# A change to a kernel

A Trainium2 kernel in Tile for eight cores. Each change is traced through the code before it is run; then its result is given, and at the end why.

## The inputs

From the reference program:

~~~python
D_MODEL = 1024
BATCH = 1
SEQ = 256
DEPTH = 2
D_MIX = D_MODEL
CONV_CH = D_MIX // 2
SGU_CH = D_MIX - CONV_CH
CONV_GROUPS = 8
SGU_HEADS = 4
SGU_HEAD_DIM = SGU_CH // SGU_HEADS
CONV_WIDTH = 31
CHUNK = 128
D_IN = 2 * CONV_CH + 2 * SGU_CH
D_FF = 2816
N_EXPERTS = 8
TOP_K = 2
N_DENSE = (DEPTH + 1) // 2
N_MOE = DEPTH // 2
EPS = 1e-6
kernel_name = "hybrid_conv_gmlp_moe_block"
_drawn_inputs = setup_float32
def setup_float32(seed: int = 0) -> dict:
    key = jax.random.key(0)
    ks = jax.random.split(key, 24)
    nrm = lambda k, shp, s: jax.random.normal(k, shp, jnp.float32) * s
    L = DEPTH
    return {
        "x": nrm(ks[0], (BATCH, SEQ, D_MODEL), 1.0),
        "norm_mix": 1.0 + nrm(ks[1], (L, D_MODEL), 0.05),
        "w_in": nrm(ks[2], (L, D_MODEL, D_IN), D_MODEL ** -0.5),
        "conv_w": nrm(ks[3], (L, CONV_WIDTH, 1, CONV_CH), CONV_WIDTH ** -0.5),
        "conv_b": nrm(ks[4], (L, CONV_CH), 0.02),
        "conv_ng": 1.0 + nrm(ks[5], (L, CONV_CH), 0.05),
        "conv_nb": nrm(ks[6], (L, CONV_CH), 0.02),
        "sgu_ng": 1.0 + nrm(ks[7], (L, SGU_CH), 0.05),
        "sgu_nb": nrm(ks[8], (L, SGU_CH), 0.02),
        "sgu_w": nrm(ks[9], (L, SGU_HEADS, CHUNK, CHUNK), CHUNK ** -0.5),
        "sgu_b": 1.0 + nrm(ks[10], (L, SGU_HEADS, CHUNK), 0.1),
        "w_out": nrm(ks[11], (L, D_MIX, D_MODEL), D_MIX ** -0.5),
        "norm_ffn": 1.0 + nrm(ks[12], (L, D_MODEL), 0.05),
        "ffn_wg": nrm(ks[13], (N_DENSE, D_MODEL, D_FF), D_MODEL ** -0.5),
        "ffn_wu": nrm(ks[14], (N_DENSE, D_MODEL, D_FF), D_MODEL ** -0.5),
        "ffn_wd": nrm(ks[15], (N_DENSE, D_FF, D_MODEL), D_FF ** -0.5),
        "moe_router": nrm(ks[16], (N_MOE, D_MODEL, N_EXPERTS), D_MODEL ** -0.5),
        "moe_wg": nrm(ks[17], (N_MOE, N_EXPERTS, D_MODEL, D_FF), D_MODEL ** -0.5),
        "moe_wu": nrm(ks[18], (N_MOE, N_EXPERTS, D_MODEL, D_FF), D_MODEL ** -0.5),
        "moe_wd": nrm(ks[19], (N_MOE, N_EXPERTS, D_FF, D_MODEL), D_FF ** -0.5),
        "norm_final": 1.0 + nrm(ks[20], (D_MODEL,), 0.05),
    }
def setup_float32(seed=0):
    import zlib
    import numpy as np
    out = dict(_drawn_inputs(seed))
    spreads = {}
    factors = {'conv_nb': 3.632, 'sgu_nb': 3.929}
    for name, (base, spread) in spreads.items():
        noise = np.random.default_rng([zlib.crc32(name.encode()), seed]).standard_normal(out[name].shape)
        drawn = base * np.exp(spread * noise) if base else spread * noise
        out[name] = __import__('jax').numpy.asarray(drawn.astype(out[name].dtype))
    for name, factor in factors.items():
        out[name] = (out[name] * factor).astype(out[name].dtype)
    return out
def setup_inputs():
    return {k: jnp.asarray(v).astype(jnp.bfloat16) for k, v in setup_float32(0).items()}
~~~

## The kernel

This version passes the check below. Parts that the changes do not touch are left out, as marked.

~~~python
import numpy as np
import concourse.bass as bass
from concourse import mybir
from concourse.masks import make_identity, make_upper_triangular
BF = mybir.dt.bfloat16
F32 = mybir.dt.float32
I32 = mybir.dt.int32
U32 = mybir.dt.uint32
AF = mybir.ActivationFunctionType
OP = mybir.AluOpType
G = [list(range(8))]
EPS = 1e-6
def input_shard_spec():
    c = ("core_a", "core_b", "hbm")
    p = ("core_a", "core_b")
    return {
        "conv_w": (None, None, None, c),
        "conv_b": (None, c),
        "conv_ng": (None, c),
        "conv_nb": (None, c),
        "sgu_ng": (None, c),
        "sgu_nb": (None, c),
# ... lines 23 to 31 left out
def kernel(tc, ins, outs):
    nc = tc.nc
    E = mybir.EngineType
    with tc.manual_schedule(engines={E.PE, E.Activation, E.DVE, E.SP}):
        _body(tc, ins, outs)
def _body(tc, ins, outs):
    nc = tc.nc
    ET = mybir.EngineType
    sy, ac, ve, pe, gp = nc.sync, nc.scalar, nc.vector, nc.tensor, nc.gpsimd
    with tc.sbuf_pool(name="const", bufs=1) as cp, tc.sbuf_pool(name="wk", bufs=1) as wk, \
            tc.sbuf_pool(name="wt", bufs=1) as wt, tc.psum_pool(name="ps", bufs=4) as pp, tc.psum_pool(name="pg", bufs=1) as gpool:
        def ps(dt=F32):
            n = 512 if dt == F32 else 1024
            return pp.tile([128, n], dt, name="b")
        gbk = [gpool.tile([128, 512], F32, name=f"g{j}") for j in range(4)]
        gps = [gbk[j // 2][:, (j % 2) * 256:(j % 2) * 256 + 256] for j in range(8)]
        xin = wk.tile([128, 2, 1024], BF, name="xin", tag="A")
        for c in range(2):
# ... lines 50 to 54 left out
        def gate(d, after):
            tc.add_manual_dep(d.ins, after.ins.name, mybir.DependencyInfo(mybir.DependencyClass.Sync, mybir.DependencyReason.DATA), reason="pace")
        def load_win(l, after=None, v=None):
            src = ins["w_in"][l].rearrange("(k p) e -> p k e", p=128)
            if not v:
                win.append(wt.tile([128, 8, 320], BF, name=f"win{l}", tag="win"))
            w = win[l]
            parts = ((128, pid * 64 + 512, 64), (0, pid * 64, 64), (64, pid * 64 + 1024, 64), (192, (pid // 2) * 128 + 1536, 128))
            for lo, col, m in parts if v is None else parts[3:] if v else parts[:3]:
                d = sy.dma_start(out=w[:, :, lo:lo + m], in_=src[:, :, bass.ds(col, m)])
                if after is not None:
                    gate(d, after)
                    after = None
        def load_wou(l, after=None):
            wo = wt.tile([128, 1024], BF, name=f"wou{l}", tag="wou")
            wou.append(wo)
            d = sy.dma_start(out=wo[0:64, :], in_=ins["w_out"][l][bass.ds(pid * 64, 64), :])
            if after is not None:
                gate(d, after)
            sy.dma_start(out=wo[64:128, :], in_=ins["w_out"][l][bass.ds(pid * 64 + 512, 64), :])
        load_win(0)
        pv = wk.tile([64, 128], BF, name="pv", tag="nsq")
        ve.memset(pv[:], 0.0)
        pw = wk.tile([64, 128], BF, name="pw", tag="nh0")
        ve.memset(pw[:], 0.0)
        dmy = cp.tile([128, 8], F32, name="dmy")
        ve.memset(dmy[:], 1.0)
        epst = cp.tile([128, 1], F32, name="epst")
        ve.memset(epst[:], EPS)
        cwv = ins["conv_w"][:].rearrange("l j o c -> l j (o c)")
        pn = wk.tile([16, 128], BF, name="pn", tag="mcs")
        ac.dma_start(out=pn[:], in_=ins["norm_mix"][:].rearrange("l (k p) -> (l k) p", p=128))
        ac.activation(dmy[:, 0:1], dmy[:, 1:2], AF.Abs_reciprocal_sqrt)
        ac.dma_start(out=pv[32:63, 0:64], in_=cwv[0])
        ac.dma_start(out=pv[32:47, 64:128], in_=cwv[0, 16:31])
        ac.dma_start(out=pv[16:18, 0:64], in_=ins["conv_b"][:])
        sgw = wk.tile([128, 2, 128], BF, name="sgw")
        sgb = wk.tile([1, 2, 128], BF, name="sgb")
        snb = wk.tile([128, 2, 64], BF, name="snb")
        xow = [wk.tile([32, 512], BF, name=f"xow{x}", tag=f"pay{x}") for x in range(2)]
        rtr = wk.tile([8, 128, 8], BF, name="rtr", tag="ag1A")
        wg0 = wt.tile([128, 8, 352], BF, name="wg0", tag="wg0")
        wu0 = wt.tile([128, 8, 352], BF, name="wu0", tag="wu0")
        wd0 = wt.tile([128, 3, 1024], BF, name="wd0", tag="wd0")
# ... lines 99 to 117 left out
        sy.dma_start(out=wd0[0:96, 2, :], in_=ins["ffn_wd"][0][256:352])
        mwg, mwu, mwd = [], [], [[], []]
        for e in range(2):
            mwg.append(wt.tile([128, 8, 1408], BF, name=f"mwg{e}"))
            mwu.append(wt.tile([128, 8, 1408], BF, name=f"mwu{e}"))
        for q in range(4):
            mwd[0].append(wt.tile([128, 3, 1024], BF, name=f"mwd0_{q}"))
        idn = cp.tile([128, 128], BF, name="idn")
        make_identity(nc, idn[:])
        one = cp.tile([128, 128], BF, name="one")
        gp.memset(one[:], 1.0)
        idf = cp.tile([128, 128], F32, name="idf")
        make_identity(nc, idf[:])
        onef = cp.tile([128, 128], F32, name="onef")
        gp.memset(onef[:], 1.0)
        cpad = wk.tile([128, 286], BF, name="cpad")
        gp.memset(cpad[:], 0.0)
        cen = cp.tile([128, 64], F32, name="cen")
        gp.memset(cen[:], -0.5 / 64)
        for h in range(2):
            gp.affine_select(out=cen[64 * h:64 * h + 64, :], in_=cen[64 * h:64 * h + 64, :], compare_op=OP.not_equal,
                             fill=0.5 - 0.5 / 64, base=0, pattern=[[-1, 64]], channel_multiplier=1)
        o64 = cp.tile([64, 64], BF, name="o64")
        gp.memset(o64[:], 1.0 / 64)
        om = cp.tile([128, 128], BF, name="om")
        gp.memset(om[:], 1.0 / 1024)
        upi = cp.tile([128, 128], BF, name="upi")
        make_upper_triangular(nc, upi[:], 1.0, diag=True)
        ups = cp.tile([128, 128], BF, name="ups")
        make_upper_triangular(nc, ups[:], 1.0, diag=False)
        iot = cp.tile([128, 256], BF, name="iot")
        gp.iota(iot[:], pattern=[[1, 256]], base=0, channel_multiplier=0, allow_small_or_imprecise_dtypes=True)
        io8 = cp.tile([32, 8], F32, name="io8")
        gp.iota(io8[:], pattern=[[1, 8]], base=0, channel_multiplier=0, allow_small_or_imprecise_dtypes=True)
        cnti = cp.tile([1, 4], I32, name="cnti")
        def table(f):
            ac.activation(dmy[:, 0:1], dmy[:, 1:2], f)
        def warm(n, bank=0):
            for _ in range(n):
                pe.matmul(gps[bank].rearrange("p (a b) -> p a b", a=2), lhsT=idn[:],
                          rhs=idn[:].unsqueeze(1).broadcast_to([128, 2, 128]), start=True, stop=True)
        moe_q = []
        wgs, wus, wds = ins["moe_wg"][0], ins["moe_wu"][0], ins["moe_wd"][0]
        for e in range(2):
            hv = [(0, 704), (704, 1408)]
            order = [(k, h) for k in range(8) for h in hv] if e == 0 else [(k, h) for h in hv for k in range(8)]
            for k, (c0, c1) in order:
                moe_q.append((0.546, mwg[e][:, k, c0:c1], wgs[e][k * 128:(k + 1) * 128, c0:c1]))
                moe_q.append((0.546, mwu[e][:, k, c0:c1], wus[e][k * 128:(k + 1) * 128, c0:c1]))
            for c in ((0, 1024),) if e == 0 else ((0, 768), (768, 1024)):
                st = 3 if c[0] else 1
                for q in range(0, 11, st):
                    n = min(st, 11 - q)
                    moe_q.append((0.794 * n * (c[1] - c[0]) / 1024, (e, q, c), wds[e][q * 128:(q + n) * 128, c[0]:c[1]].rearrange("(k p) d -> p k d", p=128)))
        def feed(t, after=None):
            first = True
            while moe_q and t >= 0.2:
                cost, dst, src = moe_q.pop(0)
                n = src.shape[-1]
                m = min(n, int(t / cost * n) // 64 * 64)
                if m < n:
                    if m < 256 or n - m < 256:
                        moe_q.insert(0, (cost, dst, src))
                        break
                    if isinstance(dst, tuple):
                        e, q, c = dst
                        rest, dst = (e, q, (c[0] + m, c[1])), (e, q, (c[0], c[0] + m))
                    else:
                        rest, dst = dst[:, m:n], dst[:, 0:m]
                    cut = (slice(None),) * (len(src.shape) - 1)
                    moe_q.insert(0, (cost * (n - m) / n, rest, src[cut + (slice(m, n),)]))
                    cost, src = cost * m / n, src[cut + (slice(0, m),)]
                t -= cost
                if isinstance(dst, tuple):
                    e, q, c = dst
                    if e == 1 and q // 3 >= len(mwd[1]):
                        mwd[1].append(wt.tile([128, 3, 1024], BF, name=f"mwd1_{q // 3}", tag=("wg0", "wu0", "wd0", "mwd1_3")[q // 3]))
                    dst = mwd[e][q // 3][:, q % 3:q % 3 + src.shape[1], c[0]:c[1]]
                d = sy.dma_start(out=dst, in_=src)
                if after is not None and first:
                    gate(d, after)
                first = False
        def evac(i, out, in_):
            if i % 2 == 0:
                return ve.tensor_copy(out, in_)
            return ac.copy(out, in_)
        HALF = ((0, 4), (4, 8))
        THIRD = ((0, 4), (4, 6), (6, 8))
        def a2a(send, name, cuts=HALF):
            tg = {"a": "recv0", "c": "recv1", "e": "recv0", "z": "recv1"}[name]
            recv = [wk.tile([128, 8, 32 * (k1 - k0)], BF, name=f"recv{name}{x}", tag=f"{tg}{x}") for x, (k0, k1) in zip("ABC", cuts)]
            n = len(cuts)
            with tc.collective(replica_groups=G, shared_outs=[r[:] for r in recv], sems=n, stream=name) as cc:
                inc = [cc.remote_dma_broadcast_einops(recv[x][:], send[x][:], remote_sem=cc.sems[x], rearrange="R p S f -> S p R f") for x in range(n)]
                for x in range(n):
                    cc.wait_inc(cc.sems[x], inc[x], acquire=[recv[x][:]])
            return recv
        def allgather(mine, name, kmajor=False):
            tg = {"b": "ag0", "d": "ag1"}[name]
            al = [wk.tile([128, 8, 128], BF, name=f"ag{name}{x}", tag=f"{tg}{x}") for x in "AB"]
            with tc.collective(replica_groups=G, shared_outs=[r[:] for r in al], sems=2, stream=name) as cc:
                inc = []
                for x in range(2):
                    if kmajor:
                        dst = al[x][:].rearrange("p r f -> p (r f)").rearrange("p (k n) -> p k n", k=4)
                        inc.append(cc.remote_dma_broadcast_einops(dst, mine[x][:].rearrange("p (k t) -> p k t", t=32), remote_sem=cc.sems[x], repeat="R p k t -> S p k (R t)"))
                    else:
                        inc.append(cc.remote_dma_broadcast_einops(al[x][:], mine[x][:], remote_sem=cc.sems[x], repeat="R p f -> S p R f"))
                for x in range(2):
                    cc.wait_inc(cc.sems[x], inc[x], acquire=[al[x][:]])
            return al
        def residual(xold):
            p = [ps(), ps()]
            for x in range(2):
                pe.matmul(p[x][:, 0:128], lhsT=idf[:], rhs=xold[:, x * 128:(x + 1) * 128], start=True, stop=False)
            return p
        def add_parts(recv, p, g, name, cuts=HALF, dt=F32):
            sq = wk.tile([128, 256], BF, name="sq" + name, tag="nsq")
            xg = wk.tile([128, 8, 32], dt, name="xg" + name, tag="nxg")
            for (k0, k1), r in zip(cuts, recv):
                x, c0 = k0 // 4, 32 * (k0 % 4)
                for s in range(8):
                    pe.matmul(p[x][:, c0:c0 + 32 * (k1 - k0)], lhsT=idn[:], rhs=r[:, s, :], start=False, stop=(s == 7 and k1 % 4 == 0))
                if k1 % 4 == 0:
                    ac.activation(sq[:, x * 128:(x + 1) * 128], p[x][:, 0:128], AF.Square)
                    ve.tensor_tensor(out=xg[:, 4 * x:4 * x + 4, :], in0=p[x][:, 0:128].rearrange("p (k t) -> p k t", t=32),
                                     in1=g[:, 4 * x:4 * x + 4].unsqueeze(2).broadcast_to([128, 4, 32]), op=OP.mult)
            return sq, xg
        def saver(p, name):
            def save():
                xn = wk.tile([128, 256], F32, name="x" + name, tag="xn" + str(int(name) % 2))
                for x in range(2):
                    ve.tensor_copy(xn[:, x * 128:(x + 1) * 128], p[x][:, 0:128])
                return xn
            return save
        def sum_norm(recv, p, g, name):
            pm = ps()
            sq, xg = add_parts(recv, p, g, name)
            for k in range(8):
                pe.matmul(pm[:, 0:32], lhsT=om[:], rhs=sq[:, k * 32:(k + 1) * 32], start=(k == 0), stop=(k == 7))
            rs = wk.tile([128, 32], F32, name="rs" + name, tag="nrs")
            ac.activation(rs[:], pm[:, 0:32], AF.Abs_reciprocal_sqrt, bias=epst[:])
            h = [wk.tile([128, 128], BF, name=f"h{name}{x}", tag=f"nh{x}") for x in range(2)]
            for x in range(2):
                last[0] = ve.tensor_tensor(out=h[x][:].rearrange("p (k t) -> p k t", t=32), in0=xg[:, 4 * x:4 * x + 4, :],
                                           in1=rs[:].unsqueeze(1).broadcast_to([128, 4, 32]), op=OP.mult)
            return saver(p, name), h
        def rstd_tok(sq, pm, name):
            for k in range(8):
                pe.matmul(pm[0:32, 0:1], lhsT=sq[:, k * 32:(k + 1) * 32], rhs=om[:, 0:1], start=(k == 0), stop=(k == 7))
            rs = wk.tile([32, 1], F32, name="rt" + name, tag="nrs")
            ac.activation(rs[:], pm[0:32, 0:1], AF.Abs_reciprocal_sqrt, bias=epst[0:32, :])
            return rs
        last = [None]
        def send_tile(name, cuts=HALF):
            send = [wk.tile([128, 8, 32 * (k1 - k0)], BF, name=f"send{name}{x}", tag=f"send{x}") for x, (k0, k1) in enumerate(cuts)]
            return send, [t[:].rearrange("p s (k t) -> p k s t", t=32) for t in send]
        def bank(j, i):
            return gps[2 * j + i]
        def evac_bank(j, sv):
            last[0] = evac(j, sv[j // 2][:, 2 * (j % 2):2 * (j % 2) + 2], gbk[j][:].rearrange("p (i s t) -> p i s t", i=2, t=32))
        def mixer(l, hT, hC, R=None, r0=None):
            w = win[l]
            pg, pau = ps(), ps()
            pvs = [ps(), ps()]
            def mm_g(k):
                pe.matmul(pg[0:64, 0:256], lhsT=w[:, k, 128:192], rhs=hT(k), start=(k == 0), stop=(k == 7))
            def mm_au(k):
                pe.matmul(pau[:, 0:256], lhsT=w[:, k, 0:128], rhs=hT(k), start=(k == 0), stop=(k == 7))
            def mm_v(k, n):
                pe.matmul(pvs[n][:, 0:128], lhsT=hC(k, n), rhs=w[:, k, 192:320], start=(k == 0), stop=(k == 7))
            th = wk.tile([64, 256], F32, name=f"th{l}", tag="mA")
            vg = wk.tile([128, 2, 128], F32, name=f"vg{l}", tag="mB")
            if R is not None:
# ... lines 292 to 297 left out
                pgR = wk.tile([64, 256], F32, name="pgR", tag="mD")
                ve.tensor_tensor(out=pgR[:], in0=pg[0:64, 0:256], in1=Rb[0:64, :], op=OP.mult)
                ac.activation(th[:], pgR[:], AF.Tanh, scale=0.5)
                for k in range(8):
# ... lines 302 to 304 left out
                for n in range(2):
                    for k in range(8):
                        mm_v(k, n)
                    ac.activation(vg[:, n, :], pvs[n][:, 0:128], AF.Gelu, scale=r0[:, n:n + 1])
            else:
                for k in range(4):
                    mm_g(k)
# ... lines 312 to 322 left out
            ug = wk.tile([128, 256], F32, name=f"ug{l}", tag="mC")
            if R is not None:
                th2 = wk.tile([64, 256], F32, name="th2", tag="mD")
                ve.scalar_tensor_tensor(out=th2[:], in0=th[:], scalar=1.0, in1=Rb[0:64, :], op0=OP.add, op1=OP.mult)
                for t0, t1 in ((0, 136), (136, 256)):
                    ve.tensor_tensor(out=cpad[0:64, 30 + t0:30 + t1], in0=th2[:, t0:t1], in1=pau[0:64, t0:t1], op=OP.mult)
                    ve.tensor_tensor(out=cpad[64:128, 14 + t0:14 + t1], in0=th2[:, t0:t1], in1=pau[0:64, t0:t1], op=OP.mult)
                ve.tensor_tensor(out=ug[64:128, :], in0=pau[64:128, 0:256], in1=Rb[64:128, :], op=OP.mult)
                ac.activation(ug[64:128, :], ug[64:128, :], AF.Gelu)
                wst0()
                bc0()
            else:
                for t0, t1 in ((0, 136), (136, 256)):
                    ve.scalar_tensor_tensor(out=cpad[0:64, 30 + t0:30 + t1], in0=th[:, t0:t1], scalar=1.0, in1=pau[0:64, t0:t1], op0=OP.add, op1=OP.mult)
                    ve.scalar_tensor_tensor(out=cpad[64:128, 14 + t0:14 + t1], in0=th[:, t0:t1], scalar=1.0, in1=pau[0:64, t0:t1], op0=OP.add, op1=OP.mult)
                ac.activation(ug[64:128, :], pau[64:128, 0:256], AF.Gelu)
            table(AF.Abs_reciprocal_sqrt)
# ... lines 340 to 343 left out
            st = wk.tile([128, 2, 6], F32, name=f"st{l}", tag="mst")
            mv = wk.tile([128, 2, 2], F32, name=f"mv{l}", tag="mmv")
            rv = wk.tile([128, 2], F32, name=f"rv{l}", tag="mrv")
            vh = wk.tile([128, 2, 64], BF, name=f"vh{l}", tag="mvh")
            for n in range(2):
                ve.bn_stats(st[:, n, :], vg[:, n, :])
            for n in range(2):
                ve.bn_aggr(mv[:, n, :], st[:, n, :])
            ac.activation(rv[:], mv[:, :, 1], AF.Abs_reciprocal_sqrt, bias=epst[:])
            sq = wk.tile([64, 256], BF, name=f"csq{l}", tag="mcs")
            ac.activation(sq[:], pc[0:64, 0:256], AF.Square, bias=bc[l][:])
            for n in range(2):
                ve.tensor_scalar(out=vh[:, n, :], in0=vg[:, n, bass.ds(voff, 64)], scalar1=mv[:, n, 0:1], scalar2=rv[:, n:n + 1], op0=OP.subtract, op1=OP.mult)
            if R is not None:
                post_conv()
            psp = ps()
            yT = wk.tile([128, 256], BF, name=f"yT{l}", tag="myT")
# ... lines 361 to 365 left out
            rc = wk.tile([64, 256], F32, name=f"rc{l}", tag="mA")
            ac.activation(rc[:], pvv[0:64, 0:256], AF.Abs_reciprocal_sqrt, bias=epst[0:64, :])
            t2 = wk.tile([128, 2, 128], F32, name=f"t2{l}", tag="mB")
            ve.scalar_tensor_tensor(out=t2[64:128], in0=psp[64:128, 0:256].rearrange("p (n t) -> p n t", n=2),
                                    scalar=par2[64:128, 24 + l:25 + l], in1=Bt[l][64:128, :].unsqueeze(1).broadcast_to([64, 2, 128]),
                                    op0=OP.mult, op1=OP.add)
            ve.tensor_tensor(out=yT[64:128, :], in0=t2[64:128].rearrange("p n t -> p (n t)"), in1=ug[64:128, :], op=OP.mult)
            tt = wk.tile([64, 256], F32, name=f"tt{l}", tag="mD")
            ve.scalar_tensor_tensor(out=tt[:], in0=pc[0:64, 0:256], scalar=bc[l][:], in1=rc[:], op0=OP.add, op1=OP.mult)
            ac.activation(yT[0:64, :], tt[:], AF.Silu, bias=par2[0:64, 26 + l:27 + l], scale=par2[0:64, 24 + l:25 + l])
            send, sv = send_tile(f"m{l}")
            for j in range(4):
                for i in range(2):
                    pe.matmul(bank(j, i), lhsT=wou[l][:, (2 * j + i) * 128:(2 * j + i + 1) * 128], rhs=yT[:], start=True, stop=True)
                evac_bank(j, sv)
            table(AF.Abs_reciprocal_sqrt)
            return send
        warm(4)
        ssq = wk.tile([128, 2], F32, name="ssq")
        junk = wk.tile([128, 2, 1024], BF, name="junk", tag="B")
        for c in range(2):
            ac.activation(junk[:, c, :], xin[:, c, :], AF.Square, accum_out=ssq[:, c:c + 1])
        r0 = wk.tile([128, 2], F32, name="r0")
        ac.activation(r0[:], ssq[:], AF.Abs_reciprocal_sqrt, bias=epst[:], scale=1.0 / 1024)
        table(AF.Gelu)
        par = cp.tile([128, 64], F32, name="par")
        par2 = cp.tile([128, 64], F32, name="par2")
        gffn = [par2[:, 0:8], par2[:, 8:16]]
        gfin = par2[:, 16:24]
        hT0 = wk.tile([128, 8, 256], BF, name="hT0", tag="C")
        parn = cp.tile([128, 16], F32, name="parn")
# ... lines 397 to 400 left out
        for c in range(2):
            for x in range(2):
# ... lines 403 to 405 left out
                ve.tensor_tensor(out=hT0[:, 4 * x:4 * x + 4, c * 128:(c + 1) * 128], in0=p[:, 0:512].rearrange("p (k t) -> p k t", k=4),
                                 in1=gmix[0][:, 4 * x:4 * x + 4].unsqueeze(2).broadcast_to([128, 4, 128]), op=OP.mult)
        ppv = gps[2].bitcast(BF)
        pe.transpose(ppv[:, 0:64], pv[:], idn[0:64, 0:64])
        dg = wk.tile([128, 2, 128], F32, name="dg", tag="nxg")
# ... lines 411 to 414 left out
        cw = [cp.tile([128, 16, 64], BF, name=f"cw{l}") for l in range(2)]
        bc = [cp.tile([64, 1], F32, name=f"bc{l}") for l in range(2)]
        wsT = [cp.tile([128, 128], BF, name=f"wsT{l}") for l in range(2)]
        Bt = [cp.tile([128, 128], F32, name=f"Bt{l}") for l in range(2)]
        def build_cw(l):
            eng = gp
            eng.tensor_tensor(out=cw[l][:], in0=cen[:].unsqueeze(1).broadcast_to([128, 16, 64]),
                              in1=(par, par2)[l][:, 32:48].unsqueeze(2).broadcast_to([128, 16, 64]), op=OP.mult)
        cbs = [cp.tile([64, 1], BF, name=f"cbb{l}") for l in range(2)]
        for l in range(2):
            ve.tensor_copy(cbs[l][:], par[0:64, 16 + l:17 + l])
        def consts0(l):
            cb = cbs[l]
            pb = gps[7]
            pe.matmul(pb[0:64, 0:1], lhsT=o64[:], rhs=cb[:], start=True, stop=True)
            return lambda: ve.tensor_tensor(out=bc[l][:], in0=par[0:64, 16 + l:17 + l], in1=pb[0:64, 0:1], op=OP.subtract)
        def consts1(l):
            pt = gps[2].bitcast(BF)
            pe.transpose(pt[:, 0:128], sgw[:, l, :], idn[:])
            return lambda: ve.tensor_tensor(out=wsT[l][:], in0=pt[:, 0:128], in1=upi[:], op=OP.mult)
        def consts2(l):
            pB = gps[3]
            pe.matmul(pB[64:128, 0:128], lhsT=snb[:, l, :], rhs=wsT[l][:], start=True, stop=False)
            pe.matmul(pB[64:128, 0:128], lhsT=one[0:1, 0:64], rhs=sgb[0:1, l, :], start=False, stop=True)
            ve.tensor_copy(Bt[l][64:128, :], pB[64:128, 0:128])
        build_cw(0)
        Rb = wk.tile([128, 256], F32, name="Rb", tag="xn1")
        def bcast_r():
            pR = gps[4]
            for n in range(2):
                pe.matmul(pR[:, n * 128:(n + 1) * 128], lhsT=onef[:], rhs=dg[:, n, :], start=True, stop=True)
            return pR
        def post_conv():
            consts2(0)
            ppw = gps[6].bitcast(BF)
            pe.transpose(ppw[:, 0:64], pw[:], idn[0:64, 0:64])
            ve.tensor_copy(par2[:], ppw[:, 0:64])
# ... lines 452 to 457 left out
        xT = wk.tile([128, 256], F32, name="xT0", tag="xn0")
        ve.tensor_copy(xT[:], pxo[:, 0:256])
        rtf = cp.tile([128, 8, 8], F32, name="rtf")
# ... lines 461 to 481 left out
        act = wk.tile([128, 3, 256], BF, name="act0", tag="C")
        kk = [128, 128, 96]
        def gu(f, pq, k0, k1):
            m = kk[f]
            for u, wsrc in enumerate((wg0, wu0)):
                for k in range(k0, k1):
                    pe.matmul(pq[u][0:m, 0:256], lhsT=wsrc[:, k, f * 128:f * 128 + m], rhs=a1[k // 4][:, k % 4], start=(k == 0), stop=(k == 7))
        def glu(f, pq):
            m = kk[f]
            sg = wk.tile([128, 256], F32, name=f"sg{f}", tag=f"sgm{f}")
            ac.activation(sg[0:m, :], pq[0][0:m, 0:256], AF.Silu)
            ve.tensor_tensor(out=act[0:m, f, :], in0=sg[0:m, :], in1=pq[1][0:m, 0:256], op=OP.mult)
# ... lines 494 to 502 left out
        send, sv = send_tile("f")
        fl = ps()
        def down(j, i, q):
            k = 2 * j + i
            pe.matmul(bank(j, i) if k < 7 else fl[:, 0:256], lhsT=wd0[0:kk[q], q, k * 128:(k + 1) * 128], rhs=act[0:kk[q], q, :], start=(q == 0), stop=(q == 2))
        for j in range(2):
            for q in range(2):
                down(j, 0, q)
        for j in range(4):
            for q in range(2 if j < 2 else 0, 3):
                down(j, 0, q)
            if j == 3:
                ac.copy(sv[1][:, 2], bank(3, 0).rearrange("p (s t) -> p s t", t=32))
            for q in range(3):
                down(j, 1, q)
            if j == 3:
                last[0] = ac.copy(sv[1][:, 3], fl[:, 0:256].rearrange("p (s t) -> p s t", t=32))
            if j < 3:
                evac_bank(j, sv)
        table(AF.Abs_reciprocal_sqrt)
        recv = a2a(send, "c")
        feed(2.85, last[0])
        build_cw(1)
        pr = residual(x1)
# ... lines 527 to 530 left out
        a2 = allgather(h2, "d", True)
        feed(10.45, last[0])
        consts2(1)
        warm(12)
        a2v = [t[:].rearrange("p r f -> p (r f)").rearrange("p (k n) -> p k n", k=4) for t in a2]
        send = mixer(1, lambda k: a2v[k // 4][:, k % 4], lambda k, n: a2v[k // 4][:, k % 4, n * 128:(n + 1) * 128])
        recv = a2a(send, "e")
        feed(3.8, last[0])
        pr = residual(x2)
        warm(10)
# ... lines 541 to 543 left out
        h3b = wk.tile([128, 256], BF, name="h3b")
        for x in range(2):
            ve.tensor_copy(h3b[:, x * 128:(x + 1) * 128].rearrange("p (k t) -> p k t", t=32), xg[:, 4 * x:4 * x + 4, :])
        rs3 = rstd_tok(sq, pm, "3")
        pl = gbk[1]
        for k in range(8):
            pe.matmul(pl[0:32, 0:8], lhsT=xg[:, k, :], rhs=rtf[:, k, :], start=(k == 0), stop=(k == 7))
        pth = [gbk[2][:].bitcast(BF), gbk[3][:].bitcast(BF)]
        for k in range(8):
            pe.transpose(pth[k // 4][0:32, (k % 4) * 128:(k % 4 + 1) * 128], h3b[:, k * 32:(k + 1) * 32], idn[:])
        pay = [wk.tile([32, 512], BF, name=f"pay{x}", tag=f"pay{x}") for x in range(2)]
        for x in range(2):
            ac.activation(pay[x][:], pth[x][0:32, 0:512], AF.Copy, scale=rs3[:])
        table(AF.Silu)
        lg = wk.tile([32, 8], F32, name="lg")
        ve.tensor_scalar(out=lg[:], in0=pl[0:32, 0:8], scalar1=rs3[:], scalar2=None, op0=OP.mult)
        m8 = wk.tile([32, 8], F32, name="m8")
        ve.max(m8[:], lg[:])
        i8 = wk.tile([32, 8], U32, name="i8")
        ve.max_index(i8[:], m8[:], lg[:])
        dl = wk.tile([32, 1], F32, name="dl")
        ve.tensor_tensor(out=dl[:], in0=m8[:, 0:1], in1=m8[:, 1:2], op=OP.subtract)
        oh = wk.tile([32, 2, 8], F32, name="oh")
        ve.tensor_tensor(out=oh[:], in0=io8[:].unsqueeze(1).broadcast_to([32, 2, 8]), in1=i8[:, 0:2].unsqueeze(2).broadcast_to([32, 2, 8]), op=OP.is_equal)
        gd = wk.tile([32, 8], BF, name="gd")
        sd = wk.tile([32, 8], F32, name="sd")
        oa = wk.tile([32, 8], F32, name="oa")
        ig = ve.tensor_tensor(out=gd[:], in0=oh[:, 0, :], in1=oh[:, 1, :], op=OP.add)
        ve.tensor_tensor(out=oa[:], in0=oh[:, 0, :], in1=oh[:, 1, :], op=OP.subtract)
        ve.tensor_scalar(out=sd[:], in0=oa[:], scalar1=dl[:], scalar2=None, op0=OP.mult)
        x3 = sv3()
        hall = [wk.tile([128, 2, 512], BF, name=f"hall{x}", tag=f"ag1{x}") for x in "AB"]
        gall = wk.tile([128, 2, 8], BF, name="gall")
        sall = wk.tile([128, 2, 8], F32, name="sall")
        with tc.collective(replica_groups=G, shared_outs=[hall[0][:], hall[1][:], gall[:], sall[:]], sems=4, stream="h") as cc:
            pat = dict(repeat="R (p c) f -> S (R p) c f", sizes={"c": 2})
            inc = [cc.remote_dma_broadcast_einops(gall[:], gd[:], remote_sem=cc.sems[0], **pat),
                   cc.remote_dma_broadcast_einops(hall[0][:], pay[0][:], remote_sem=cc.sems[1], **pat),
                   cc.remote_dma_broadcast_einops(hall[1][:], pay[1][:], remote_sem=cc.sems[2], **pat),
                   cc.remote_dma_broadcast_einops(sall[:], sd[:], remote_sem=cc.sems[3], **pat)]
            for x, t in enumerate((gall, hall[0], hall[1], sall)):
                cc.wait_inc(cc.sems[x], inc[x], acquire=[t[:]])
        feed(100, ig)
# ... lines 587 to 597 left out
        mf = wk.tile([128, 2, 2], F32, name="mf")
        ve.tensor_copy(mf[:], gall[:, :, bass.ds(off, 2)])
        cnt = wk.tile([1, 4], I32, name="cnt")
        ve.tensor_scalar(out=cnt[0:1, 0:2], in0=pkv[0:1, 2, bass.ds(off, 2)], scalar1=64.0, scalar2=None, op0=OP.max)
        po = wk.tile([128, 6], F32, name="po")
        ve.tensor_copy(po[:].rearrange("p (j e) -> p j e", e=2), pkv[:, :, bass.ds(off, 2)])
        gt = wk.tile([128, 2, 2], F32, name="gt")
        P = wk.tile([128, 2, 2, 256], BF, name="P", tag="send0")
        PG = wk.tile([128, 2, 2, 256], BF, name="PG", tag="send1")
        nE = {}
        def load_shapes(i, engines):
            for eng, et in engines:
                _, v = nc.values_load_multi_w_load_instructions(cnt[0:1, i:i + 2], engines=(et,), min_val=1, max_val=256,
                                                                skip_runtime_bounds_check_because="a count of 0/1 flags over 256 tokens, clamped from below when written")
                eng.move_shape([eng.shape_register(i), eng.shape_register(i + 1)], [[(1, v[0])], [(1, v[1])]])
                if i == 2 and eng is pe:
                    eng.move_shape([eng.shape_register(6), eng.shape_register(7)], [[(1, (v[0] + 1) // 2)], [(1, (v[1] + 1) // 2)]])
                    for e in range(2):
                        nE[(eng, "t2", e)] = eng.shape_register(6 + e)
                for e in range(2):
                    nE[(eng, e) if i == 0 else (eng, "b2", e)] = eng.shape_register(i + e)
        def build_p(e):
            for c in range(2):
                ve.tensor_scalar(out=P[:, c, e, :], in0=iot[:], scalar1=po[:, 2 * c + e:2 * c + e + 1], scalar2=mf[:, c, e:e + 1], op0=OP.is_equal, op1=OP.mult)
        build_p(0)
        load_shapes(0, ((pe, ET.PE), (ac, ET.Activation), (ve, ET.DVE)))
        hse = [wk.tile([128, 8, 256], BF, name="hs0", tag="A"), wk.tile([128, 8, 256], BF, name="hs1", tag="B")]
        sgt = []
        for i in range(3):
            t = wk.tile([128, 256], F32, name=f"sgm{i}", tag=f"sgm{i}")
            gp.memset(t[:], 0.0)
            sgt.append(t)
        ys = [[wk.tile([128, 1024], BF, name=f"ys{e}{x}", tag=("ag0", "recv0")[e] + x) for x in "AB"] for e in range(2)]
        for e in range(2):
            gp.memset(ys[e][1][:], 0.0)
        def dyn_copy(i, e, out, in_):
            if i % 2 == 0:
                ve.tensor_copy(out.shape_from_register(nE[(ve, e)]), in_.shape_from_register(nE[(ve, e)]))
            else:
                ac.activation(out.shape_from_register(nE[(ac, e)]), in_.shape_from_register(nE[(ac, e)]), AF.Copy)
        def gather(e):
            r = nE[(pe, e)]
            for j in range(4):
                p = ps()
                for i in range(2):
                    k = 2 * j + i
                    for c in range(2):
                        pe.matmul(p[:, i * 256:(i + 1) * 256].shape_from_register(r), lhsT=hall[k // 4][:, c, (k % 4) * 128:(k % 4) * 128 + 128],
                                  rhs=P[:, c, e, :].shape_from_register(r), start=(c == 0), stop=(c == 1))
                for i in range(2):
                    dyn_copy(i, e, hse[e][:, 2 * j + i, :], p[:, i * 256:(i + 1) * 256])
        aTs = [wk.tile([128, 11, 256], BF, name=f"aT{e}", tag="C" if e == 0 else "Cx") for e in range(1)]
        def gate_up(e, f, aT):
            r = nE[(pe, e)]
            p = [gps[2 * (f % 4)], gps[2 * (f % 4) + 1]]
            for u, wsrc in enumerate((mwg[e], mwu[e])):
                for k in range(8):
                    pe.matmul(p[u].shape_from_register(r), lhsT=wsrc[:, k, f * 128:(f + 1) * 128],
                              rhs=hse[e][:, k, :].shape_from_register(r), start=(k == 0), stop=(k == 7))
            sg = sgt[f % 3]
            ac.activation(sg[:].shape_from_register(nE[(ac, e)]), p[0].shape_from_register(nE[(ac, e)]), AF.Silu)
            ve.tensor_tensor(out=aT[:, f, :], in0=sg[:], in1=p[1], op=OP.mult)
        Gm = wk.tile([128, 2, 2, 256], BF, name="Gm")
        def build_pg():
            sdl = wk.tile([128, 2, 2], F32, name="sdl")
            ve.tensor_copy(sdl[:], sall[:, :, bass.ds(off, 2)])
            ac.activation(sdl[:], sdl[:], AF.Tanh, scale=0.5)
            ve.scalar_tensor_tensor(out=gt[:], in0=sdl[:], scalar=1.0, in1=mf[:], op0=OP.add, op1=OP.mult)
            for e in range(2):
                for c in range(2):
                    ve.tensor_scalar(out=PG[:, c, e, :], in0=P[:, c, e, :], scalar1=gt[:, c, e:e + 1], scalar2=0.5, op0=OP.mult, op1=OP.mult)
        def build_g():
            for e in range(2):
                p = ps(BF)
                for b in range(2):
                    for c in range(2):
                        pe.transpose(p[:, b * 256 + c * 128:b * 256 + c * 128 + 128], PG[:, c, e, b * 128:(b + 1) * 128], idn[:])
                for b in range(2):
                    evac(b, Gm[:, e, b, :].rearrange("p (q c) -> p c q", c=2), p[:, b * 256:(b + 1) * 256].rearrange("p (c q) -> p c q", c=2))
        def down_j(e, aT, yd, j, split=None):
            r = nE[(pe, e)]
            for i in range(2):
                k = 2 * j + i
                o = split[i] if split else bank(j, i)
                for f in range(11):
                    pe.matmul(o.shape_from_register(r), lhsT=mwd[e][f // 3][:, f % 3, k * 128:(k + 1) * 128],
                              rhs=aT[:, f, :].shape_from_register(r), start=(f == 0), stop=(f == 10))
                if split:
                    evac(i + 1, yd[:, k, :], o)
            if not split:
                evac(j, yd[:, 2 * j:2 * j + 2, :], gbk[j][:].rearrange("p (i t) -> p i t", i=2))
        def slotmajor(e, j, yd):
            for b in range(2):
                p = ps(BF)
                for i in range(2):
                    o, w = p[:, i * 128:(i + 1) * 128], idn[:]
                    if b == 1:
                        o, w = (t.shape_from_register(nE[(pe, "t2", e)]) for t in (o, w))
                    pe.matmul(o, lhsT=yd[:, 2 * j + i, b * 128:(b + 1) * 128], rhs=w, is_transpose=True, start=True, stop=True)
                o, q = ys[e][b][:, j * 256:(j + 1) * 256], p[:, 0:256]
                if b == 0:
                    ve.tensor_copy(o, q)
                else:
                    r = nE[(ac, "b2", e)]
                    ac.activation(o.shape_from_register(r), q.shape_from_register(r), AF.Copy)
        def comb(e, b, o, k, first, last):
            q = Gm[:, e, b, :]
            if b == 1:
                o = o.shape_from_register(nE[(pe, "b2", e)])
                q = q.shape_from_register(nE[(pe, "b2", e)])
            pe.matmul(o, lhsT=ys[e][b][:, k * 128:(k + 1) * 128], rhs=q, start=first, stop=last)
        def comb_k(o, k):
            comb(0, 0, o, k, True, False)
            comb(0, 1, o, k, False, False)
            comb(1, 0, o, k, False, False)
            comb(1, 1, o, k, False, True)
        gather(0)
        build_p(1)
        n2 = wk.tile([1, 2], F32, name="n2")
        ve.tensor_scalar(out=n2[:], in0=po[0:1, 4:6], scalar1=128.5, scalar2=255.0, op0=OP.is_gt, op1=OP.mult)
        ve.tensor_scalar(out=cnt[0:1, 2:4], in0=n2[:], scalar1=1.0, scalar2=None, op0=OP.add)
        aT = aTs[0]
        for f in range(11):
            gate_up(0, f, aT)
            if f == 1:
                build_pg()
            if f == 6:
                build_g()
        gather(1)
        yd0 = wk.tile([128, 8, 256], BF, name="yd0", tag="A")
        for j in range(4):
            down_j(0, aT, yd0, j)
        load_shapes(2, ((pe, ET.PE), (ac, ET.Activation)))
        aT = wk.tile([128, 11, 256], BF, name="aT1", tag="C")
        for f in range(11):
            gate_up(1, f, aT)
            if 1 <= f <= 4:
                slotmajor(0, f - 1, yd0)
            if f == 5:
                pz = [ps() for _ in range(4)]
        send, sv = send_tile("z", THIRD)
        yd1 = wk.tile([128, 8, 256], BF, name="yd1", tag="B")
        gp.memset(yd1[:], 0.0)
        def comb_j(j, eng, bk):
            for i in range(2):
                comb_k(bk[:, i * 256:(i + 1) * 256], 2 * j + i)
            last[0] = evac(eng, sv[0][:, 2 * j:2 * j + 2], bk[:].rearrange("p (i s t) -> p i s t", i=2, t=32))
        def comb_1(k, bk):
            comb_k(bk[:, 0:256], k)
            last[0] = evac(k, sv[k // 2 - 1][:, k % 2], bk[:, 0:256].rearrange("p (s t) -> p s t", t=32))
        r1 = nE[(pe, 1)]
        def down_f(f, k, o, start):
            pe.matmul(o.shape_from_register(r1), lhsT=mwd[1][f // 3][:, f % 3, k * 128:(k + 1) * 128],
                      rhs=aT[:, f, :].shape_from_register(r1), start=start, stop=(f == 10))
        oA = [gbk[0], gbk[1], gbk[2], gbk[3], pz[0], pz[1]]
        o3 = pz[2:4]
        def down_3(f0, f1):
            for f in range(f0, f1):
                for i in range(2):
                    down_f(f, 6 + i, o3[i][:, 0:256], f == 0)
        def slot_j(j, bk):
            p = bk[:].bitcast(BF)
            for b in range(2):
                for i in range(2):
                    o, w = p[:, b * 256 + i * 128:b * 256 + (i + 1) * 128], idn[:]
                    if b == 1:
                        o, w = (t.shape_from_register(nE[(pe, "t2", 1)]) for t in (o, w))
                    pe.matmul(o, lhsT=yd1[:, 2 * j + i, b * 128:(b + 1) * 128], rhs=w, is_transpose=True, start=True, stop=True)
            ve.tensor_copy(ys[1][0][:, j * 256:(j + 1) * 256], p[:, 0:256])
            r = nE[(ac, "b2", 1)]
            ac.activation(ys[1][1][:, j * 256:(j + 1) * 256].shape_from_register(r), p[:, 256:512].shape_from_register(r), AF.Copy)
        for f in range(11):
            for k in range(6):
                down_f(f, k, oA[k][:, 0:256], f == 0)
        for k in range(6):
            dyn_copy(k, 1, yd1[:, k, :], oA[k][:, 0:256])
        down_3(0, 6)
        slot_j(0, gbk[0])
        slot_j(1, gbk[1])
        slot_j(2, gbk[2])
        down_3(6, 9)
        comb_j(0, 0, pz[0])
        down_3(9, 11)
        for i in range(2):
            dyn_copy(1, 1, yd1[:, 6 + i, :], o3[i][:, 0:256])
        comb_j(1, 1, pz[1])
        slot_j(3, gbk[3])
        comb_1(4, gbk[0])
        comb_1(5, gbk[1])
        comb_1(6, gbk[2])
        comb_1(7, pz[0])
        table(AF.Abs_reciprocal_sqrt)
        recv = a2a(send, "z", THIRD)
        pr = residual(x3)
        warm(3)
        pm = ps()
        sq, xg = add_parts(recv, pr, gfin, "4", THIRD, BF)
        rs4 = rstd_tok(sq, pm, "4")
        fin = [wk.tile([32, 512], BF, name=f"fin{x}", tag=f"pay{x}") for x in range(2)]
        fall = [wk.tile([128, 2, 512], BF, name=f"fall{x}", tag=f"ag0{x}") for x in "AB"]
        for x in range(2):
            pth = gbk[2 + x][:].bitcast(BF)
            for k in range(4):
                pe.transpose(pth[0:32, k * 128:(k + 1) * 128], xg[:, 4 * x + k, :], idn[:])
            if x == 0:
                ac.activation(fin[x][:], pth[0:32, 0:512], AF.Copy, scale=rs4[:])
            else:
                ve.tensor_scalar(out=fin[x][:], in0=pth[0:32, 0:512], scalar1=rs4[:], scalar2=None, op0=OP.mult)
        with tc.collective(replica_groups=G, shared_outs=[t[:] for t in fall], sems=2, stream="y") as cc:
            inc = [cc.remote_dma_broadcast_einops(fall[x][:], fin[x][:], remote_sem=cc.sems[x], repeat="R (p c) f -> S (R p) c f", sizes={"c": 2}) for x in range(2)]
            for x in range(2):
                cc.wait_inc(cc.sems[x], inc[x], acquire=[fall[x][:]])
        for x in range(2):
            (sy, ac)[x].dma_start(out=outs[0][0].rearrange("(q c) d -> q c d", c=2)[:, :, x * 512:(x + 1) * 512], in_=fall[x][:])
~~~

## The check

Each version is built for the chip and then run in the instruction-level simulator with its race detector on. The run must end, and the outputs must be finite and agree with the reference within bounds. A version can fail by a data race, a semaphore race, a deadlock, NaN or inf, wrong values, a read of memory that it has not written, or a refusal by the build. The simulator fills memory that was never written with NaN and refuses most reads of bytes that still belong to an earlier tile. Tile gives a tile its slot at its first write; tiles of one tag take their slots in the order in which the code first writes them, while other ready work may be reordered; a deadlock over slots is found when the kernel is built. The race detector takes semaphore waits and drains, with what follows from them, as order. Queue order serves between TensorE's matmuls and transposes, except in the row-tile case below; on another engine it does not order a compute instruction's write after an earlier compute instruction's read, whatever the distance. It also counts as data races, when nothing orders them, two engines on one PSUM bank and 32-partition quadrant, reads included; two matmuls from different row tiles of one tiling mode into one bank and quadrant; and two Pool instructions in which different Q7 cores both read or both write the same 16 partitions, the cores being counted from each operand's start partition. A wait on an engine's compute instruction covers its earlier compute instructions. Most reads of SBUF or PSUM bytes last written under another tensor's name are refused, padding included.

## Change 1, to the kernel above

~~~diff
--- before.py
+++ after.py
@@ -159,13 +159,14 @@
         moe_q = []
         wgs, wus, wds = ins["moe_wg"][0], ins["moe_wu"][0], ins["moe_wd"][0]
         for e in range(2):
-            hv = [(0, 704), (704, 1408)]
-            order = [(k, h) for k in range(8) for h in hv] if e == 0 else [(k, h) for h in hv for k in range(8)]
-            for k, (c0, c1) in order:
-                moe_q.append((0.546, mwg[e][:, k, c0:c1], wgs[e][k * 128:(k + 1) * 128, c0:c1]))
-                moe_q.append((0.546, mwu[e][:, k, c0:c1], wus[e][k * 128:(k + 1) * 128, c0:c1]))
-            for c in ((0, 1024),) if e == 0 else ((0, 768), (768, 1024)):
-                st = 3 if c[0] else 1
+            order = [(k, 1, h) for k in range(8) for h in ((0, 704), (704, 1408))] if e == 0 else \
+                [(k, 1, (0, 1024)) for k in range(8)] + [(k, 2, (1024, 1408)) for k in range(0, 8, 2)]
+            for k, n, (c0, c1) in order:
+                for wt_sb, wt_dr in ((mwg, wgs), (mwu, wus)):
+                    moe_q.append((0.546 * n * (c1 - c0) / 704, wt_sb[e][:, k:k + n, c0:c1],
+                                  wt_dr[e][k * 128:(k + n) * 128, c0:c1].rearrange("(k p) f -> p k f", p=128)))
+            for c in ((0, 1024),) if e == 0 else [(j * 256, (j + 1) * 256) for j in range(4)]:
+                st = 3 if e else 1
                 for q in range(0, 11, st):
                     n = min(st, 11 - q)
                     moe_q.append((0.794 * n * (c[1] - c[0]) / 1024, (e, q, c), wds[e][q * 128:(q + n) * 128, c[0]:c[1]].rearrange("(k p) d -> p k d", p=128)))
@@ -183,7 +184,7 @@
                         e, q, c = dst
                         rest, dst = (e, q, (c[0] + m, c[1])), (e, q, (c[0], c[0] + m))
                     else:
-                        rest, dst = dst[:, m:n], dst[:, 0:m]
+                        rest, dst = dst[:, :, m:n], dst[:, :, 0:m]
                     cut = (slice(None),) * (len(src.shape) - 1)
                     moe_q.insert(0, (cost * (n - m) / n, rest, src[cut + (slice(m, n),)]))
                     cost, src = cost * m / n, src[cut + (slice(0, m),)]
@@ -729,32 +730,37 @@
             down_j(0, aT, yd0, j)
         load_shapes(2, ((pe, ET.PE), (ac, ET.Activation)))
         aT = wk.tile([128, 11, 256], BF, name="aT1", tag="C")
-        for f in range(11):
+        for f in range(8):
             gate_up(1, f, aT)
             if 1 <= f <= 4:
                 slotmajor(0, f - 1, yd0)
             if f == 5:
                 pz = [ps() for _ in range(4)]
+        r1 = nE[(pe, 1)]
+        pu = ((pz[0], gbk[0]), (pz[1], gbk[1]), (pz[2], gbk[2]))
+        for k in range(8):
+            for f in range(8, 11):
+                for u, wsrc in enumerate((mwg[1], mwu[1])):
+                    pe.matmul(pu[f - 8][u][:, 0:256].shape_from_register(r1), lhsT=wsrc[:, k, f * 128:(f + 1) * 128],
+                              rhs=hse[1][:, k, :].shape_from_register(r1), start=(k == 0), stop=(k == 7))
+        for f in range(8, 11):
+            sg = sgt[f % 3]
+            ac.activation(sg[:].shape_from_register(nE[(ac, 1)]), pu[f - 8][0][:, 0:256].shape_from_register(nE[(ac, 1)]), AF.Silu)
+            ve.tensor_tensor(out=aT[:, f, :], in0=sg[:], in1=pu[f - 8][1][:, 0:256], op=OP.mult)
         send, sv = send_tile("z", THIRD)
         yd1 = wk.tile([128, 8, 256], BF, name="yd1", tag="B")
         gp.memset(yd1[:], 0.0)
-        def comb_j(j, eng, bk):
-            for i in range(2):
-                comb_k(bk[:, i * 256:(i + 1) * 256], 2 * j + i)
-            last[0] = evac(eng, sv[0][:, 2 * j:2 * j + 2], bk[:].rearrange("p (i s t) -> p i s t", i=2, t=32))
-        def comb_1(k, bk):
-            comb_k(bk[:, 0:256], k)
-            last[0] = evac(k, sv[k // 2 - 1][:, k % 2], bk[:, 0:256].rearrange("p (s t) -> p s t", t=32))
-        r1 = nE[(pe, 1)]
-        def down_f(f, k, o, start):
-            pe.matmul(o.shape_from_register(r1), lhsT=mwd[1][f // 3][:, f % 3, k * 128:(k + 1) * 128],
-                      rhs=aT[:, f, :].shape_from_register(r1), start=start, stop=(f == 10))
-        oA = [gbk[0], gbk[1], gbk[2], gbk[3], pz[0], pz[1]]
-        o3 = pz[2:4]
-        def down_3(f0, f1):
+        oD = ((gbk[3], pz[3]), (gbk[0], gbk[1]))
+        oc = (pz[2], gbk[2])
+        def down_1(j, f0, f1):
             for f in range(f0, f1):
                 for i in range(2):
-                    down_f(f, 6 + i, o3[i][:, 0:256], f == 0)
+                    k = 2 * j + i
+                    pe.matmul(oD[j % 2][i][:, 0:256].shape_from_register(r1), lhsT=mwd[1][f // 3][:, f % 3, k * 128:(k + 1) * 128],
+                              rhs=aT[:, f, :].shape_from_register(r1), start=(f == 0), stop=(f == 10))
+            if f1 == 11:
+                for i in range(2):
+                    dyn_copy(i, 1, yd1[:, 2 * j + i, :], oD[j % 2][i][:, 0:256])
         def slot_j(j, bk):
             p = bk[:].bitcast(BF)
             for b in range(2):
@@ -766,26 +772,30 @@
             ve.tensor_copy(ys[1][0][:, j * 256:(j + 1) * 256], p[:, 0:256])
             r = nE[(ac, "b2", 1)]
             ac.activation(ys[1][1][:, j * 256:(j + 1) * 256].shape_from_register(r), p[:, 256:512].shape_from_register(r), AF.Copy)
-        for f in range(11):
-            for k in range(6):
-                down_f(f, k, oA[k][:, 0:256], f == 0)
-        for k in range(6):
-            dyn_copy(k, 1, yd1[:, k, :], oA[k][:, 0:256])
-        down_3(0, 6)
-        slot_j(0, gbk[0])
-        slot_j(1, gbk[1])
-        slot_j(2, gbk[2])
-        down_3(6, 9)
-        comb_j(0, 0, pz[0])
-        down_3(9, 11)
+        def comb_e(e, k, o):
+            for b in range(2):
+                comb(e, b, o, k, e == 0 and b == 0, e == 1 and b == 1)
+        def comb_i(j, i, bk):
+            for e in range(2):
+                comb_e(e, 2 * j + i, bk[:, i * 256:(i + 1) * 256])
+            if i == 1:
+                x, k = (0, 2 * j) if j < 2 else (j - 1, 0)
+                last[0] = evac(j, sv[x][:, k:k + 2], bk[:].rearrange("p (i s t) -> p i s t", i=2, t=32))
+        down_1(0, 0, 11)
+        for j in range(3):
+            down_1(j + 1, 0, 6)
+            slot_j(j, pz[j % 2])
+            down_1(j + 1, 6, 9)
+            comb_i(j, 0, oc[j % 2])
+            down_1(j + 1, 9, 11)
+            comb_i(j, 1, oc[j % 2])
+        slot_j(3, pz[1])
+        oc = oD[0]
         for i in range(2):
-            dyn_copy(1, 1, yd1[:, 6 + i, :], o3[i][:, 0:256])
-        comb_j(1, 1, pz[1])
-        slot_j(3, gbk[3])
-        comb_1(4, gbk[0])
-        comb_1(5, gbk[1])
-        comb_1(6, gbk[2])
-        comb_1(7, pz[0])
+            comb_e(0, 6 + i, oc[i][:, 0:256])
+        for i in range(2):
+            comb_e(1, 6 + i, oc[i][:, 0:256])
+            last[0] = evac(i, sv[2][:, i], oc[i][:, 0:256].rearrange("p (s t) -> p s t", t=32))
         table(AF.Abs_reciprocal_sqrt)
         recv = a2a(send, "z", THIRD)
         pr = residual(x3)
~~~

### Trace

1. Hunks in order.
 - Hunk 1: `moe_q` entries for `mwg`/`mwu` become 3-D (`[:, k:k + n, c0:c1]`). Expert 1 is cut into 1024 columns per k, then 384 columns per pair of k. Its `wds` pieces become four 256-column quarters with `st = 3`.
 - Hunk 2: the split in `feed` slices the last of three axes.
 - Hunk 3: `gate_up(1, f)` runs for f 0..7. f 8..10 go k-outer into six banks, `pz[0..2]` and `gbk[0..2]`. `comb_j`, `comb_1`, `down_f` and `down_3` go; `oD`, `oc` and `down_1` come.
 - Hunk 4: the tail becomes a pipeline over j of down, slot and comb, with new writes into `sv`.

2. Hunk 1, coverage. For e=1, `(k, 1, (0, 1024))` for k 0..7 and `(k, 2, (1024, 1408))` for k 0,2,4,6 cover all 8 x 1408 columns of each tile. For e=0, 704 + 704 covers 1408. First trip: dst `[128, 1, 704]`, source rows 0:128 rearranged to `[128, 1, 704]`. Last trip of e=1: dst `mwu[1][:, 6:8, 1024:1408]` and source rows 768:1024 as `[128, 2, 384]`. Shapes agree, and `(k p)` puts row k*128+p at partition p, as the matmuls expect. Runs are 768 bytes or more.

3. The `wds` quarters: q = 0,3,6,9 with n = 3,3,3,2 gives 11 rows, and j = 0..3 gives 1024 columns. `dst = mwd[e][q // 3][:, q % 3:q % 3 + src.shape[1], c[0]:c[1]]` has q % 3 = 0 for e=1, so 3 or 2 rows fit in the tile. For e=0, `st` is 1 as before. Is the tile creation still in order? In quarter 0, q//3 runs 0,1,2,3, each equal to `len(mwd[1])` on arrival, so tags `wg0`, `wu0`, `wd0`, `mwd1_3` are taken in the old order.

4. Hunk 2: does every non-tuple entry have three axes? Both sources are 3-D and both destinations keep `k:k + n`, so `dst[:, :, m:n]` is a column cut, and `cut` holds two full slices for the source. The local `n` in `feed` is `src.shape[-1]`, a width. Widths 256 and 384 never split, since m or n-m would be under 256; the entry is put back and the loop breaks. A width of 1024 splits at a multiple of 64. Total cost is about 52.4, so `feed(100, ig)` empties the queue whatever the earlier calls took.

5. Could a `mwd1` DMA wait forever for `wg0`? Cost ahead of it is 17.47 + 8.73 + 17.47 = 43.7, as before the change. Some feed calls are left out, so the exact call is not visible; the wait is for the dense FFN's PE reads of `wg0`. The cost ahead of the tile is unchanged and the printed lines show no reversed dependence.

6. Hunk 3, slots for `ps`. `slotmajor` for f 1..4 makes eight short-lived tiles, then `pz` takes four. First writes are `pz[0]`, `pz[1]`, `pz[2]` at k=0 with f 8, 9, 10, and `pz[3]` in `down_1(0, 0, 11)` at i=1. Creation order equals write order. The next `ps` tiles, in `residual(x3)`, come after the last `pz` read. No slot cycle.

7. Are the six interleaved accumulation groups safe? The Trainium skill's PSUM page says that a `first_mm` clears the bits of its whole bank in the quadrants written, so two open groups that both use `first_mm` may not share one. The six targets lie in six banks, each one group with `start=(k == 0)`. `gbk[0..2]` were read for f = 4, 5, 6; those tiles keep their names, so Tile orders the new write after those reads. f=7 uses `gbk[3]`, outside the six.

8. DVE reads `in1=pu[f - 8][1][:, 0:256]` whole, while the matmul writes only the register's columns. Are the tails written? They belong to `gbk[0..2]`, columns 0:256. `mixer(1)` writes `bank(j, i)` over all 256 columns of each, and `evac(j, yd[...], gbk[j][:]...)` of expert 0 already reads those halves whole. The bf16 transposes put in `gbk[2]` read as finite fp32. The product's tail lands in `aT` columns that `down_1` never streams, since it reads with r1. The gate side, in fresh `pz` tiles, is read only through the register shape. That closes the NaN question.

9. `sgt[f % 3]` for 8, 9, 10 is 2, 0, 1: three tiles, previously used by f = 5, 6, 7. `hse[1]` is still read at f 8..10 and shares tag "B" with `yd1`. `gp.memset(yd1[:], 0.0)` is written after those matmuls, so the slot is given after their release.

10. Hunk 4, banks by hand.
 - `down_1(0)`: `gbk[3]`, `pz[3]`.
 - j=0: down 1 in `gbk[0]`, `gbk[1]`; slot in `pz[0]`; comb in `pz[2]`.
 - j=1: down 2 in `gbk[3]`, `pz[3]`; slot in `pz[1]`; comb in `gbk[2]`.
 - j=2: down 3 in `gbk[0]`, `gbk[1]`; slot in `pz[0]`; comb in `pz[2]`.
 - End: slot 3 in `pz[1]`; k = 6, 7 in `gbk[3]`, `pz[3]`.
 While a down group is open (f 0..5, 6..8, 9..10) neither slot nor comb touches its two banks. In `comb_i` the i=0 group has finished all four matmuls before i=1 starts in the same bank, and clearing bits keeps data.

11. Does any consumer run before its producer? `slot_j(j)` reads `yd1[:, 2j + i]`, copied by the `f1 == 11` branch of down j: j=0 before the loop, j=1 at the end of trip 0, j=3 at the end of trip 2. `comb_i(j, ...)` reads `ys[1]` columns from j*256 that `slot_j(j)` has just filled. Columns of `yd1` past the count come from the memset.

12. `slot_j` on `pz`: four transposes in bf16 columns 0:512. The t2 register is 1 or 128 and b2 is 1 or 256. ACT reads column 256 alone, or 256:512 fully written; DVE reads 0:256, always written. DVE and ACT read the same bank, and the Trainium skill counts even two reads as a collision. Both go through the one tile, whose same-bank pairs of engines Tile orders. In the `dyn_copy` calls of `down_1`, DVE and ACT have separate banks.

13. Outputs: `comb_i` writes `sv[0][:, 0:2]`, `sv[0][:, 2:4]`, `sv[1][:, 0:2]`; the end writes `sv[2][:, 0]` and `sv[2][:, 1]`. With THIRD the sizes are 4, 2, 2, so all eight k are filled. Final flags: `comb_e(0, 6 + i)` starts both banks, `comb_e(1, 6 + i)` adds and stops; each bank has one group. The b=0 matmul covers 256 columns, so evacuation reads written data. `send0` and `send1` replace P and PG after their last reads in `gather(1)` and `build_g`.

14. Weighing: no fault was met. The riskiest new access is the whole-width DVE read of `gbk[0..2][:, 0:256]` after a register-width matmul; the full writes in `mixer(1)` under the same tiles close it. Next is bank reuse in the j loop, closed by the table in step 10. What remains uncertain is the feed lines left out. The forecast is that the check passes.

Verdict before the run: it passes the check (chance of passing: 87 in 100).

### Result

The version passed the check.

## Why change 1 passed

A near version read memory that it had not written, or went out of bounds:

~~~text
concourse.bass_interp.WorkerFailure: Worker process crashed during simulation: 1 (exit code 1), 2 (exit code 1), 3 (exit code 1), 4 (exit code 1), 5 (exit code 1), 6 (exit code 1), 7 (exit code 1), 8 (exit code 1)
Worker 1 raised RuntimeError: Attempt to read data for psum tensor b_1682 (id: 58) accessed memory that's potentially conflicting with
- b_628 (line 45, id: 24)
- b_816 (line 45, id: 32)
- b_1629 (line 45, 
~~~

From that version to this one:

~~~diff
--- before.py
+++ after.py
@@ -738,5 +738,5 @@
                 pz = [ps() for _ in range(4)]
         r1 = nE[(pe, 1)]
-        pu = ((gbk[0], gbk[1]), (pz[0], pz[1]), (pz[2], pz[3]))
+        pu = ((pz[0], gbk[0]), (pz[1], gbk[1]), (pz[2], gbk[2]))
         for k in range(8):
             for f in range(8, 11):
@@ -751,5 +751,6 @@
         yd1 = wk.tile([128, 8, 256], BF, name="yd1", tag="B")
         gp.memset(yd1[:], 0.0)
-        oD = ((gbk[2], gbk[3]), (gbk[0], gbk[1]))
+        oD = ((gbk[3], pz[3]), (gbk[0], gbk[1]))
+        oc = (pz[2], gbk[2])
         def down_1(j, f0, f1):
             for f in range(f0, f1):
@@ -786,9 +787,9 @@
             slot_j(j, pz[j % 2])
             down_1(j + 1, 6, 9)
-            comb_i(j, 0, pz[2 + j % 2])
+            comb_i(j, 0, oc[j % 2])
             down_1(j + 1, 9, 11)
-            comb_i(j, 1, pz[2 + j % 2])
+            comb_i(j, 1, oc[j % 2])
         slot_j(3, pz[1])
-        oc = (gbk[2], gbk[3])
+        oc = oD[0]
         for i in range(2):
             comb_e(0, 6 + i, oc[i][:, 0:256])
~~~

The riskiest place is the full-width DVE read `in1=pu[f - 8][1][:, 0:256]`: the matmuls before it write only the columns that `shape_from_register(r1)` allows. The deciding rule is the check's statement that most reads of bytes still belonging to an earlier tile are refused.

This version keeps the read legal with `pu = ((pz[0], gbk[0]), (pz[1], gbk[1]), (pz[2], gbk[2]))`. Every up result lies in a `gbk` tile. Those tiles are allocated once, and `mixer(1)` has already written columns 0:256 of each in full through `bank(j, i)` with `rhs=yT[:]`. The gate results lie in the fresh `pz` tiles, and ACT reads them only through the register shape.

The near version had `(pz[0], pz[1]), (pz[2], pz[3])` for f = 9 and 10, so DVE read `pz[1]` and `pz[3]` whole. Past the count, those bytes still belonged to earlier `ps()` tiles. The message names psum tensor `b_1682` against `b_628`, `b_816` and `b_1629`, and `name="b"` is what `ps()` gives. The part printed names no instruction; likely the tile is `pz[1]`, read first. The new `oD` and `oc` move the other work to fit: `pz[3]` is read by count in `dyn_copy`, then written in full by `comb_e(0, 6 + i, ...)` before its whole read.

The trace in hindsight. The forecast was right. Step 8 decided it: it asked whether the tails of `in1` are written, and separated `gbk` up results from "fresh `pz` tiles" read through the register. That is the distinction that the near version's `pu` breaks. The 768 bytes of step 2 hold for whole queue pieces only, since `feed` may cut a wider one down to 256 columns, or 512 bytes. Recounted: cost ahead of `mwd1` is 17.47 + 8.73 + 17.47 = 43.67, the total 52.41, and `sv` is filled as 2 + 2 + 2 + 1 + 1 = 8. Step 5 rested partly on left-out `feed` calls. The pass settles that doubt for the build and the simulated run, along with the bank reuse of step 10; nothing here was run on a chip.

To carry over. When matmuls of register-set width move to other PSUM tiles, check each consumer that still reads the full width: its tile needs an earlier full write under its own name, while a freshly allocated pool tile may be read only as far as it was written.
